# A change to a kernel

A Trainium2 kernel in raw Bass. Each change is traced through the code before it is run; then its result is given, and at the end why.

## The inputs

From the reference program:

~~~python
D_MODEL = 1024
BATCH = 1
SEQ = 1024
DEPTH = 1
D_MIX = D_MODEL
ATT_HEADS = 8
ATT_KV_HEADS = 2
ATT_HEAD_DIM = D_MIX // 16
ATT_WIDTH = ATT_HEADS * ATT_HEAD_DIM
ATT_KV_WIDTH = ATT_KV_HEADS * ATT_HEAD_DIM
WINDOW = 128
MLSTM_HEADS = 4
MLSTM_WIDTH = D_MIX - ATT_WIDTH
MLSTM_HEAD_DIM = MLSTM_WIDTH // MLSTM_HEADS
MLSTM_CHUNK = 64
QK_CONV_WIDTH = 4
IN_COLS = ATT_WIDTH + 2 * ATT_KV_WIDTH + 4 * MLSTM_WIDTH + 2 * MLSTM_HEADS
X_HEADS = 4
X_HEAD_DIM = D_MODEL // X_HEADS
MEM_LEN = 256
D_FF = 2816
FFN_CONV_WIDTH = 3
RMS_EPS = 1e-6
NEG_BIG = -1e30
CHUNK = 64
HEAD_DIM = 64
D_RWKV = 512
D_ATT = 512
D_MIX_2 = D_RWKV + D_ATT
N_RWKV_HEADS = D_RWKV // HEAD_DIM
N_ATT_HEADS = D_ATT // HEAD_DIM
LORA_W = 64
LORA_A = 64
N_LEFT_CHUNKS = 8
BAND = (N_LEFT_CHUNKS + 1) * CHUNK
REL_CLIP = 128
N_REL = CHUNK + REL_CLIP
GN_EPS = 64e-5
D_SHIFT = 4 * D_RWKV + LORA_W + LORA_A
D_IN = D_SHIFT + 4 * D_ATT
_drawn_inputs = setup_inputs
def setup_inputs(seed=0):
    out = dict(first_inputs(seed))
    for name, value in second_inputs(seed + 1).items():
        if name != "x":
            out[name + "_2"] = value
    return out
def setup_inputs(seed=0):
    import zlib
    import numpy as np
    out = dict(_drawn_inputs(seed))
    spreads = {}
    factors = {'norm_mix_g': 6.933,
     'conv_qk_b': 41.621,
     'attn_sinks': 38.528,
     'norm_xattn_g': 8.0,
     'norm_mem_g': 8.0,
     'norm_ffn_g': 3.826,
     'conv_ffn_b': 5.488,
     'norm_final_g': 2.873,
     'b_ada_2': 4.604,
     'w2_2': 5.276,
     'k_k_2': 200.0,
     'k_a_2': 17.404,
     'lnx_g_2': 12.647,
     'lnx_b_2': 64.0,
     'q_norm_g_2': 22.724,
     'k_norm_g_2': 22.964,
     'rel_bias_2': 30.922}
    for name, (base, spread) in spreads.items():
        noise = np.random.default_rng([zlib.crc32(name.encode()), seed]).standard_normal(out[name].shape)
        drawn = base * np.exp(spread * noise) if base else spread * noise
        out[name] = jnp.asarray(drawn.astype(out[name].dtype))
    for name, factor in factors.items():
        out[name] = (out[name] * factor).astype(out[name].dtype)
    return out
~~~

## The kernel

This version passes the check below. Parts that the changes do not touch are left out, as marked.

~~~python
from contextlib import ExitStack
import concourse.bass as bass
from concourse import mybir
F32 = mybir.dt.float32
F32R = mybir.dt.float32r
TOTAL = 52736
ALU = mybir.AluOpType
ACT = mybir.ActivationFunctionType
AX = mybir.AxisListType
MUL, ADD, SUB, MAX, MIN = ALU.mult, ALU.add, ALU.subtract, ALU.max, ALU.min
EH = 0.6065306597126334
SC = 0.25 * 128.0 ** -0.5
NSLOT = 4
# ... lines 14 to 17 left out
    at = 0
# ... lines 19 to 22 left out
NCOLS = _lay(COLS, [("g_mix", 8), ("g_x", 8), ("g_mem", 8), ("g_ffn", 8), ("g_fin", 8), ("g_n2", 8), ("c", 8),
                    ("b_ada", 24), ("convw", 32), ("convb", 8), ("fw", 66), ("fb", 22), ("mu", 17), ("w0", 4),
                    ("a0", 4), ("kk", 4), ("ka", 4), ("rk", 4), ("qng", 1), ("kng", 1), ("bg", 1), ("gmin", 1), ("gexp", 1)])
NROWS = _lay(ROWS, [("sinks", 8), ("lng", 512), ("lnb", 512)])
NCST = _lay(CST, [("I", 128), ("ones", 128), ("bo", 2), ("mst", 128), ("selh", 512), ("selp", 512)])
NSMALL = 800 + -(NCOLS + NROWS + NCST) % 16
X0 = NCOLS + NROWS + NCST + 32 + NSMALL
PIECES = [X0, 8192, 2048 * NSLOT, 16384, (TOTAL - X0 - 32768) // 16 * 16]
G0 = X0 + 8192
W0 = G0 + NSLOT * 2048
# ... lines 33 to 35 left out
        self.take, self.sems, self.n, self.value, self.marks, self.strict = take, {}, {}, {}, {}, False
# ... lines 37 to 40 left out
    def on(self, name, *event, by=1):
        self.n[name] = self.n.get(name, 0) + by
        assert self.value.setdefault((name, *event), self.n[name]) == self.n[name], (name, event)
        return self.sem(name), by
    def also(self, name, *event):
        assert self.value.setdefault((name, *event), self.n[name]) == self.n[name], (name, event)
    def at(self, name, *event):
        assert not self.strict or (name, *event) in self.value, (name, event)
        return self.sem(name), self.value.get((name, *event), 1)
    def mark(self, engine, name):
        self.marks[engine, name] = {n: v for n, v in self.n.items() if n.endswith("." + engine)}
# ... lines 52 to 69 left out
    def wait_ge(self, sem, value):
        if self.seen.get(id(sem), 0) < value:
            self.seen[id(sem)] = value
            self.eng.wait_ge(sem, value)
# ... lines 74 to 76 left out
        self.free = [[i, [], 0.0] for i in items]
    def take(self):
        return tuple(self.free.pop(0)[0:2])
    def give(self, item, *events):
        self.free.append([item, list(events), 0.0])
        Places.given.append(self.free[-1])
    def soonest(self, n, never):
        return self.free[n - 1][2] if len(self.free) >= n else never
def v3(ap, k):
    return ap.rearrange("p (k n) -> p k n", k=k)
# ... lines 87 to 100 left out
class Memory:
    def __init__(self, nc, ctx, d):
        self.SB, self.SR, self.d = [], [], d
        for i, n in enumerate(PIECES):
            with nc.sbuf_tensor(f"SB{i}", [128, n], F32) as t:
                self.SB.append(t)
            self.SR.append(ctx.enter_context(nc.sbuf_tensor(f"SR{i}", [128, n], F32R)))
# ... lines 108 to 111 left out
        at = 0
# ... lines 113 to 118 left out
        self.I = self.cs("I")
# ... lines 120 to 129 left out
    def f32(self, a, n):
        return self.seen(self.SB, a, n)
# ... lines 132 to 135 left out
    def col(self, name, i=0, n=1):
        o = COLS[name][0] + i
        return self.fixed["cols"][:, o:o + n]
# ... lines 139 to 144 left out
    def pair(self, b):
        return self.PS[:, 1024 * b:1024 * b + 1024]
    def bank(self, b):
        return self.PS[:, 512 * b:512 * b + 512]
    def parts(self, a, b, n=512):
        hi, lo = ([self.f32r(o + k * n, n) for k in range(8)] for o in (a, b))
        fhi, flo = ([self.f32(o + k * n, n) for k in range(8)] for o in (a, b))
        return hi, lo, fhi, flo, self.f32(a, 8 * n)
# ... lines 153 to 161 left out
    def first(self):
        work, f32, small = self.work, self.f32, self.small
        self.xh = [[f32(X0 + 4096 * h + 512 * k, 512) for k in range(8)] for h in range(2)]
        self.xs = [[self.XT[:, k, 512 * h:512 * h + 512] for k in range(8)] for h in range(2)]
        self.aqT, self.akT = v3(work(8192, 4096), 4), work(12288, 1024)
        self.avt = v3(work(13312, 1024), 8)
        self.mqk = [work(14336 + 1024 * m, 1024) for m in range(8)]
        self.mva = work(22528, 4128).rearrange("p (t h e) -> p t h e", t=8, h=4)
        self.mo = v3(work(26656, 4096), 4)
        self.pads_m = [work(30752, 516), work(31268, 516)]
        self.tmp = work(31784, 512)
# ... lines 173 to 183 left out
        self.XA = [self.akT, work(13312, 1024)]
        self.Cb = [v3(work(31784, 516), 4), v3(work(6144, 516), 4)]
        self.hbuf = [work(0, 1024), work(1024, 1024)]
        self.memT = [work(28672 + 256 * k, 256) for k in range(8)]
# ... lines 188 to 193 stand in the diff
        self.HM = self.parts(W0 + 30720, W0 + 28672, 256)
        self.H2 = [self.HB, self.HA]
        self.pads_f = [work(6144, 514), work(6658, 514)]
        place = [W0 + (16384 + 1024 * m if m < 16 else 1024 * (m - 16)) for m in range(22)]
# ... lines 198 to 209 left out
        self.av = [f32(G0 + 2048 * u + 1024 * i, 1024) for u in (2, 3) for i in range(2)]
# ... lines 211 to 218 left out
        self.lo, self.hsq = work(31746, 512), work(32258, 512)
# ... lines 220 to 233 left out
        hs = lambda h: slice(512 * h, 512 * h + 512)
# ... lines 235 to 237 left out
class Job:
    def __init__(self, name, w, c0, cn, count, src, ready, step, drain, N=512, K=8, cut=8, rows=128, dst=None,
                 view=None, func=ACT.Copy, scale=1.0, wait=(), half=0, base=0):
        self.name, self.w, self.c0, self.cn, self.count, self.src, self.ready = name, w, c0, cn, count, src, ready
        self.step, self.drain, self.N, self.K, self.cut, self.rows, self.dst = step, drain, N, K, cut, rows, dst
        self.view, self.func, self.scale, self.half, self.base = view or (lambda ps: ps), func, scale, half, base
        self.wait = wait if callable(wait) else lambda t: list(wait)
        self.staged, self.aside = {}, dst == "aside"
        if self.aside:
            self.dst, self.wait = (lambda t: self.staged[t][0]), (lambda t: self.staged[t][1])
class Norm:
    def __init__(self, src, ready, gain, parts, free=(), T=512, bias=None, to=None, extra=()):
        self.src, self.ready, self.gain, self.hi, self.lo, self.sq = src, ready, gain, parts[0], parts[1], parts[2]
        self.to, self.squares = to or parts[3], parts[4]
        self.split, self.free, self.T, self.bias, self.extra = to is None, list(free), T, bias, list(extra)
class Scaling:
    def __init__(self, src, ready, free, col, dst, at, l2=False, late=()):
        self.src, self.ready, self.free, self.col, self.at = src, ready, list(free), col, at
        self.dst, self.l2, self.late = dst, l2, list(late)
def normed(tag):
    return lambda k: [("rms.v", "lo", tag, k)]
def tables(m):
    d, jobs = m.d, {}
    def job(name, *a, **k):
        jobs[name] = Job(name, *a, **k)
    hs = lambda h: slice(512 * h, 512 * h + 512)
    UP = lambda e, name: [("upto", e, name)]
# ... lines 265 to 280 stand in the diff
        job(f"q{h}", d["wq"], 0, 128, 8, m.H2[h], normed(f"x{h}"), "copy", "gemm.a",
            dst=lambda t, h=h: m.qx[:, t, hs(h)], wait=UP("pe", "kv0"))
        job(f"o{h}", d["wo"], 0, 128, 8, m.H2[h], lambda k, h=h: [("cross.v", "lo", n) for n in range(4 * h, 4 * h + 4)],
            "add", "gemm.v", dst=lambda t, h=h: m.xs[h][t], half=h,
            wait=lambda t, h=h: [("gemm.v", "ev", f"out{h}", t)])
        job(f"ug{h}", d["w_up"], 0, 128, 22, m.HB, normed(f"ffn{h}"), "conv_f", "gemm.a", half=h,
            dst=lambda t: m.gf[t], wait=UP("pe", "down0" if h else "o1"))
        job(f"uu{h}", d["w_up"], 2816, 128, 22, m.HB, normed(f"ffn{h}"), "up", "gemm.v", half=h)
        job(f"down{h}", d["w_down"], 0, 128, 8, (m.ghi, m.glo), lambda k, h=h: [("ffn.v", "lo", h, k)], "add",
            "gemm.v", K=22, dst=lambda t, h=h: m.xs[h][t], half=h,
            wait=lambda t, h=h: [("gemm.v", "ev", f"o{h}", t)])
        w, src, ok = d["w_in2"], m.H2[h], normed(f"n2{h}")
        job(f"av{h}2", w, 3200, 512, 4, src, ok, "copy", "gemm.a", half=h, dst="aside")
        for j in range(4):
            for name, c0, step, drain in (("bq", 2176, "copy", "gemm.a"), ("bk", 2688, "copy", "gemm.a"),
                                          ("bg", 3712, "swish", "gemm.v")):
                job(f"{name}{h}{j}", w, c0 + 128 * j, 128, 1, src, ok, step, drain, cut=1, half=h, dst="aside")
        for name, c0, count, dst, base in (("lo", 2048, 1, [[m.lo], [m.lo]], 16), ("r", 0, 4, m.rr, 0), ("k", 512, 4, m.kk, 4),
# ... lines 299 to 301 left out
            else:
                job(f"{name}{h}", w, c0, 128, count, src, ok, "shift", "gemm.a", cut=1 if h else 2, half=h, base=base,
                    wait=([("pre.pe", "kn", 3)] if name in "kv" else UP("pe", "gemm0")) if h else UP("pe", "down1"),
                    dst=lambda t, dst=dst, h=h: dst[h][t])
        job(f"fin{h}", d["w_out2"], 0, 128, 8, m.OP2[h], lambda k, h=h: [("fin.v", "lo", h, k)], "out", "gemm.v",
            cut=8 if h else 2, half=h)
    job("kx", d["wkv"], 0, 128, 8, m.HM, normed("mem"), "copy", "gemm.a", N=256, dst=lambda t: m.kx[:, t, :],
        wait=UP("pe", "kv0"))
    for c in range(2):
        job(f"vx{c}", d["wkv"], 1024 + 512 * c, 512, 2, m.HM, normed("mem"), "copy", "gemm.a",
            dst=lambda t, c=c: m.vx[:, t, 512 * c:512 * c + 512], wait=UP("pe", "kv0"))
    col = lambda name: lambda k: m.col(name, k)
# ... lines 314 to 320 stand in the diff
                   [*mldone, ("upto", "a", "parts"), ("upto", "v", "parts")]),
        "x1": Norm(m.xs[1], added("out1"), col("g_x"), m.HA, UP("pe", "kv0")),
        "ffn0": Norm(m.xs[0], added("o0"), col("g_ffn"), m.HB, UP("pe", "o0")),
        "ffn1": Norm(m.xs[1], added("o1"), col("g_ffn"), m.HB, UP("pe", "up0")),
    }
    for h in range(2):
        free = UP("pe", ("up1", "down1")[h])
        norms[f"fin{h}"] = Norm(m.xs[h], added(f"down{h}"), col("g_fin"), m.H2[h], free, to=m.xs[h])
# ... lines 329 to 344 left out
def chain(*streams):
    rest = []
    for g in streams:
        ended = False
        while not ended:
            steps, ended = advance(g)
            if isinstance(steps, float):
                yield steps
                continue
            rest += steps
            if not ended:
                yield rest
                rest = []
    return rest
def staggered(units, depth):
    units, live = list(units), []
# ... lines 361 to 385 left out
def work(step):
# ... lines 387 to 415 left out
    if name[:6] == "gates_":
        return {"gates_f": [("pe", 1.8), ("a", 1.2)], "gates_log": [("a", 4.0), ("v", 0.7)],
                "gates_scan": [("v", 4.6)], "gates_max": [("v", 2.8)], "gates_exp": [("a", 1.1), ("v", 2.4), ("a", 2.1)],
# ... lines 419 to 425 stand in the diff
        "rms_rcp": [("v", 3.4)], "hs_sq": [("a", 0.65)],
        "hs_sum": [("pe", 0.9)], "hs_fin": [("v", 0.2), ("a", 1.5), ("v", 0.2)], "hs_t": [("pe", 0.45), ("v", 0.7)],
        "hs_o": [("pe", 0.86), ("v", 0.75)], "lora_t": [("a", 1.9)], "lora": [("pe", 0.9), ("a", 0.75), ("a", 0.75)],
# ... lines 429 to 438 left out
class Order:
    def __init__(self, m):
        self.m = m
        self.jobs, self.norms, self.heads = tables(m)
# ... lines 443 to 445 left out
        self.busy, self.now, self.done = dict.fromkeys(("pe", "v", "a", "g"), 0.0), 0.0, set()
        self.pairs, self.banks = Places([0, 1]), Places([4, 5, 6, 7])
# ... lines 448 to 450 left out
    def emit(self, *steps):
        self.steps += steps
    def run(self, g):
        ended = False
        while not ended:
            steps, ended = advance(g)
            self.steps += steps
# ... lines 458 to 466 left out
    def flow(self, main, *sides):
        sides = [[self.busy["pe"], i, g, False] for i, g in enumerate(sides)]
        live = sides + ([[0.0, len(sides), main, True]] if main else [])
        while live:
            pe = self.busy["pe"]
            s = min(live, key=lambda s: (max(s[0], pe), s[1]))
            self.now = max(s[0], pe)
            Places.given = []
            try:
                steps = next(s[2])
            except StopIteration as e:
                live.remove(s)
                steps = e.value or []
            if isinstance(steps, float):
                s[0] = steps
                if s[3] or len(live) == 1:
                    self.busy["pe"] = max(pe, min(steps, *[x[0] for x in live if x is not s] or [steps]))
                continue
            end = late = ready = 0.0 if s[3] else self.now
            for step in steps:
                if step[0] == "slab" and not self.slabs[step[1]][5]:
                    self.steps.append(step)
                    continue
                chained = step[0][:3] == "ev_" or step[0] == "hs_sum"
                self.steps.append(step)
                late = max(late, self.placed(step, end if chained else ready))
                if step[0] not in ("pre_x", "pre_add", "pre_i"):
                    end = late
            for x in Places.given:
                x[2] = max([self.busy.get(e[0].split(".")[-1], late) for e in x[1]], default=late)
            if not s[3]:
                s[0] = end + 0.2
    def room(self, *needs):
# ... lines 500 to 504 left out
    def after(self, *names):
        while not self.done.issuperset(names):
            yield self.now + 0.5
    def mark(self, name):
        self.steps.append(("mark", name))
    def slab(self, w, k0, kn, c0, cn, parts=True):
        self.slabs.append((w, k0, kn, c0, cn, parts))
        return len(self.slabs) - 1
# ... lines 513 to 524 left out
    def drained(self, j, t, b, q):
        self.banks.give(b, (j.drain, "ev", j.name, t))
        if j.aside:
            i, free = self.stage.take()
            j.staged[t] = (self.m.staging[i], free, i)
            if j.name[:2] not in ("bq", "bk"):
                event = {"shift": ("shift.a", "silu") if j.name[0] == "g" else ("shift.v", "o")}.get(j.step, (j.drain, "ev"))
                self.store(i, j, t, *event, j.name, t)
        if j.step in ("conv_m", "conv_f", "shift"):
            self.conv += 1
            if j.step == "conv_m":
                self.pending += [("conv_t", j, t), ("conv_o", j, t)]
            return ("ev_" + j.step, j, t, b, q, self.conv - 1)
        return ("ev_" + j.step, j, t, b, q)
    def gemmT(self, name, first=0, count=None):
# ... lines 540 to 558 left out
    def gemmN(self, name):
# ... lines 560 to 570 left out
        for t in range(j.count):
            while j.aside and not self.stage.free:
                yield steps or self.now + 0.5
                steps = self.stored(True)
            steps.append(self.drained(j, t, got[t][0], q))
        self.done.add(name)
        yield steps
    def rms(self, tag, room=lambda *needs: ()):
        n = self.norms[tag]
        yield [("rms_sq", tag)]
        yield [("rms_add", tag, 0)]
        yield [("rms_add", tag, 1), ("rms_add", tag, 2)]
        yield from room((self.banks, 1))
        b, free = self.banks.take()
        self.banks.give(b, ("rms.v", "mean", tag))
        yield [("rms_sum", tag, b, free)]
        yield from room((self.pairs, 1))
        b, free = self.pairs.take()
        steps = [("rms_rcp", tag, b, free)]
        for k in range(8):
            steps.append(("rms_out", tag, k, b))
            if k % 2 and k < 7:
                yield steps
                steps = []
        self.pairs.give(b, ("rms.v", "o", tag, 7))
        self.done.add(tag)
        return steps
    def ada(self):
        for i in range(12):
            while self.tile < 5 + 3 * i:
                yield self.now + 0.5
            yield from self.room((self.banks, 2))
            b, free = self.banks.take()
            q = self.slab(self.m.d["w_ada"], 0, 8, 256 * i, 256, False)
            self.banks.give(b, ("ada.v", "row", i))
            yield [("slab", q), ("ada_mm", i, b, free, q)]
            yield from self.room((self.banks, 1))
            b, free = self.banks.take()
            self.banks.give(b, ("ada.v", "mod", i))
            yield [("ada_t", i, b, free)]
        self.done.add("ada")
        yield [("ada_end",)]
# ... lines 613 to 617 left out
        b, free = self.pairs.take()
# ... lines 619 to 628 left out
        b, free = self.pairs.take()
# ... lines 630 to 634 left out
        b, free = self.banks.take()
# ... lines 636 to 639 left out
    def windows(self, units):
        while units:
            yield from self.window(*units.pop(0))
    def attended(self):
        yield from self.after(*[("win", u) for u in range(16)])
        self.done.add("att")
        yield [("mark", "att")]
    def gate_logs(self):
        for h in range(2):
            yield from self.after(f"gate{h}", "ha")
            yield [("gates_log", h)]
    def gates(self):
        yield from self.after("g")
        yield from self.room((self.pairs, 1))
        b, free = self.pairs.take()
        self.pairs.give(b, ("gates.v", "m"))
        yield [("gates_f", b, free)]
        yield [("gates_scan", b)]
        yield [("gates_max",)]
        yield [("gates_exp",)]
        yield from self.room((self.banks, 1))
        b, free = self.banks.take()
        self.banks.give(b, ("gates.v", "mc"))
        yield [("gates_t", b, free)]
        self.done.add("gates")
    def mlstm(self, *heads):
        for h in heads:
# ... lines 667 to 676 left out
            for c in range(8):
                yield from self.room((self.banks, 1 + (c < 7)))
                b, free = self.banks.take()
                b2, free2 = self.banks.take() if c < 7 else (None, None)
                if c < 7:
                    self.banks.give(b2, ("ml.v", "C", h, c))
                yield [("ml_c", h, c, b, free, b2, free2)]
                self.banks.give(b, ("ml.v", "h", h, c))
                yield [("ml_h", h, c, b)]
            yield from self.room((self.pairs, 1))
# ... lines 687 to 692 stand in the diff
            self.P.give(i, ha)
        for i in range(2):
            self.PT.give(i, ha)
        self.done.add("ha")
        yield [("mark", "ha"), ("alibi",)]
        yield from self.after("mix1")
    def flagged(self, name, *steps):
        self.done.add(name)
        yield list(steps)
    def cross(self, n):
        b, free = self.pairs.take()
# ... lines 704 to 707 left out
        b, free = self.pairs.take()
# ... lines 709 to 712 left out
        b, free = self.pairs.take()
# ... lines 714 to 727 left out
    def head_norm(self, tag, places):
# ... lines 729 to 731 left out
        b, bfree = places.take()
# ... lines 733 to 737 left out
        b, free = places.take()
# ... lines 739 to 752 left out
        before = f"qk{h}{j - 1}" if j else "qk03" if h else "kk0"
# ... lines 754 to 779 left out
        banks = [(2 * got[a * (n > 3)][0] + a * (n < 4), got[a * (n > 3)][1]) for a in range(2)]
        p = [self.P.take() for _ in range(2)]
        st = self.stat()
        for i, (b, free) in enumerate(got):
# ... lines 784 to 822 left out
        b, free = places.take()
# ... lines 824 to 889 left out
        b, free = P8.take()
# ... lines 891 to 941 left out
    def opens(self):
# ... lines 943 to 953 left out
        self.done.add("open")
    def split_pairs(self):
        self.eight = Places([])
        for _ in range(2):
            i, free = self.pairs.take()
            for b in range(2):
# ... lines 960 to 976 stand in the diff
        self.mark("parts")
        self.run(T("out0"))
        self.emit(("mem_load",))
        self.together(T("out1"), chain(self.rms("mem"), self.rms("x0")))
        self.mark("kv0")
        self.together(chain(T("kx"), N("vx0"), N("vx1")), self.rms("x1"))
        self.mark("kv")
# ... lines 984 to 1012 left out
        self.pairs, self.P, self.PT = Places([]), Places([]), Places([])
        units = [(j, n) for j in range(4) for n in range(8)]
# ... lines 1015 to 1018 left out
        self.banks = self.eight
        for i, free, _ in self.pairs.free:
# ... lines 1021 to 1028 left out
def tensor_program(pe, w, m, S, o):
    on, at, bank, pair, cs = S.on, S.at, m.bank, m.pair, m.cs
# ... lines 1031 to 1033 left out
    def mm(j, b, free, q, ka, kb):
        _, k0, kn, _, cn, _ = o.slabs[q]
        out = bank(b)[0:j.rows, 0:j.N]
        whi, wlo = m.slot_hi(q % NSLOT, kn, cn), m.slot_lo(q % NSLOT, kn, cn)
        hi, lo = j.src[0:2]
# ... lines 1039 to 1050 left out
    def mmN(j, got, q, ka, kb):
        _, k0, kn, _, cn, _ = o.slabs[q]
        whi, wlo = m.slot_hi(q % NSLOT, kn, cn), m.slot_lo(q % NSLOT, kn, cn)
        w.wait_ge(*at("split.v", q))
        for t, (b, free) in enumerate(got):
# ... lines 1056 to 1060 left out
            for k in range(ka, kb):
                hi, lo = j.src[0][k][:, sl], j.src[1][k][:, sl]
# ... lines 1063 to 1068 left out
    def rms_sum(tag, b, free):
# ... lines 1070 to 1075 left out
    def ada_mm(n, b, free, q):
        view = m.slot_raw(q % NSLOT, 8, 256)
        w.wait_ge(*at(f"slot{q % NSLOT}", q))
        w.wait_ge(*at("ada.a", "c"))
# ... lines 1080 to 1086 left out
    def ada_t(n, b, free):
        ps = half(n % 2)
        w.wait_ge(*at("ada.v", "row", n))
        for e in S.each(free):
            w.wait_ge(*e)
        pe.matmul(bank(b)[ps, 0:4], m.arow, m.I[:, 0:128:32], start=True, stop=True).then_inc(*on("ada.pe", "t", n))
    def win_s(n, jp, b, free, p, pfree, st):
# ... lines 1094 to 1101 stand in the diff
            for a in range(2):
                i = pe.matmul(s[:, 2 * a + jj, 0:W], m.aqT[64 * a:64 * a + 64, 2 * jp + jj, n * 128:(n + 1) * 128],
                              m.akT[64 * a:64 * a + 64, (n + 1) * 128 - W:(n + 1) * 128], start=True, stop=True)
        i.then_inc(*on("win.pe", "s", n, jp))
    def win_t(n, jp, b, free, p, q, qfree):
        nk = 2 if n else 1
        P = v3(m.Pv[p], 4)
# ... lines 1109 to 1134 left out
    def gates_f(b, free):
# ... lines 1136 to 1146 left out
        for q, (src, ready) in enumerate(((c1, ("gates.v", "c1")), (iR, ("gates.a", "ws")), (fR, ("gates.a", "em")))):
# ... lines 1148 to 1278 left out
        for _, free in banks:
# ... lines 1280 to 1324 left out
        half = cp // 4
# ... lines 1326 to 1447 left out
    do = dict(mark=lambda name: S.mark("pe", name), mm=mm, mmN=mmN, rms_sum=rms_sum, ada_mm=ada_mm, ada_t=ada_t, win_s=win_s,
# ... lines 1449 to 1457 left out
def vector_program(v, w, m, S, o):
    on, at, bank, pair, small = S.on, S.at, m.bank, m.pair, m.small
    split = [0]
    def slab(q):
        limit = min(q + 3, o.wall if q < o.wall else len(o.slabs))
        while split[0] < limit:
            p = split[0]
            split[0] += 1
            _, _, kn, _, cn, parts = o.slabs[p]
            if parts:
                a = G0 + 2048 * (p % NSLOT)
# ... lines 1469 to 1474 stand in the diff
        for e in S.each(j.wait(t)):
            w.wait_ge(*e)
        v.tensor_scalar(j.dst(t), bank(b)[0:8, :], m.col("bg")[0:8, :], None, ADD).then_inc(
            *on("gemm.v", "ev", j.name, t))
    def ev_add(j, t, b, q):
        w.wait_ge(*at("gemm.pe", q))
        for e in S.each(j.wait(t)):
            w.wait_ge(*e)
        v.tensor_tensor(j.dst(t), bank(b), j.dst(t), ADD).then_inc(*on("gemm.v", "ev", j.name, t))
    def ev_swish(j, t, b, q):
        w.wait_ge(*at("gemm.a", "tanh", j.name, t))
        v.scalar_tensor_tensor(out=j.dst(t), in0=j.dst(t), scalar=1.0, in1=bank(b), op0=ADD, op1=MUL).then_inc(
            *on("gemm.v", "ev", j.name, t))
    def conv(j, t, c, K, pads, weight, bias, tail):
        pad, out, first = pads[c % 2], j.dst(t), K - 1
        if j.half:
            w.wait_ge(*at("conv.v", "tail", j.name[:-1] + "0", t))
            v.tensor_copy(pad[:, 0:first], tail).then_inc(*on("conv.v", "head", j.name, t))
# ... lines 1493 to 1507 left out
    def ev_conv_m(j, t, b, q, c):
# ... lines 1509 to 1519 left out
        v.tensor_tensor(g, bank(b), g, MUL).then_inc(*on("gemm.v", "ev", j.name, t))
        w.wait_ge(*at("ffn.a", "hi", j.half, t))
        v.tensor_tensor(m.glo[t], g, m.ghi[t].bitcast(F32), SUB).then_inc(*on("ffn.v", "lo", j.half, t))
# ... lines 1523 to 1548 left out
    def rms_add(tag, i):
        n = o.norms[tag]
        part = lambda k, c: n.squares[:, k * n.T:(k + c) * n.T]
        if i < 2:
            w.wait_ge(*at("rms.a", "sq", tag, 4 * i + 3))
            v.tensor_tensor(part(4 * i, 2), part(4 * i, 2), part(4 * i + 2, 2), ADD).then_inc(*on("rms.v", "add", tag, i))
        else:
            w.wait_ge(*at("rms.v", "add", tag, 1))
            v.tensor_tensor(part(0, 2), part(0, 2), part(4, 2), ADD).then_inc(*on("rms.v", "add4", tag))
            w.wait_ge(*at("rms.v", "add4", tag))
            v.tensor_tensor(part(0, 1), part(0, 1), part(1, 1), ADD).then_inc(*on("rms.v", "add", tag, 2))
    def rms_sum(tag, b, free):
        n = o.norms[tag]
        w.wait_ge(*at("rms.pe", "sum", tag))
        v.tensor_scalar(n.sq[0], bank(b)[:, 0:n.T], 1.0 / 1024, 1e-6, MUL, ADD).then_inc(*on("rms.v", "mean", tag))
    def rms_rcp(tag, b, free):
        n = o.norms[tag]
        w.wait_ge(*at("rms.a", "root", tag))
# ... lines 1567 to 1572 stand in the diff
            w.wait_ge(*at("rms.a", "hi", tag, i))
            v.tensor_tensor(n.lo[i], n.to[i], n.hi[i].bitcast(F32), SUB).then_inc(*on("rms.v", "lo", tag, i))
        w.wait_ge(*at("cols", 0))
        w.wait_ge(*at("rms.v", "inv", tag))
        for e in S.each([*n.free, *n.extra]):
            w.wait_ge(*e)
        v.scalar_tensor_tensor(out=n.to[k], in0=n.src[k], scalar=n.gain(k), in1=pair(b)[:, 0:n.T], op0=MUL,
                               op1=MUL).then_inc(*on("rms.v", "o", tag, k))
# ... lines 1581 to 1584 left out
    def ada_mm(n, b, free, q):
        w.wait_ge(*at("gemm.pe", q))
        if n:
            w.wait_ge(*at("ada.pe", "t", n - 1))
        v.tensor_copy(m.arow, bank(b)[:, 0:64]).then_inc(*on("ada.v", "row", n))
    def ada_t(n, b, free):
# ... lines 1591 to 1642 left out
    def gates_scan(b):
        iR, _, bR, mR, c1, wi = m.R
# ... lines 1645 to 1727 left out
        hi, lo = m.MX[h][0:2]
# ... lines 1729 to 1734 left out
        mx, nm, sm, _ = stats(st, 4)
# ... lines 1736 to 1756 left out
        v.tensor_tensor(crossed(1, n), h8(pair(b)), crossed(0, n).bitcast(F32), SUB).then_inc(*on("cross.v", "lo", n))
# ... lines 1758 to 1883 left out
    def pre_kn(cp, got):
        KN = m.per[cp % 2]["KN"]
# ... lines 1886 to 1908 left out
    def pre_turn(cp, l, got):
        w.wait_ge(*at("pre.pe", "turn", cp, l))
        for a in range(2):
            T = heads(m.per[cp % 2]["KN"][:, 0:512], a)
            w.wait_ge(*(at("pre.v", "T", cp, l - 1, a) if l else at("pre.v", "T", cp)))
            v.tensor_tensor(T, h4(bank(got[a][0])[:, 0:256]), T, ADD).then_inc(*on("pre.v", "T", cp, l, a))
# ... lines 1915 to 1960 left out
    def seq_var(cp):
        st = small[:, 672 + 16 * (cp % 2):688 + 16 * (cp % 2)]
        w.wait_ge(*at("seq.a", "sq", cp))
# ... lines 1964 to 1966 left out
    def seq_norm(cp):
        y, st = m.ych[cp % 2], small[:, 672 + 16 * (cp % 2):688 + 16 * (cp % 2)]
        w.wait_ge(*at("seq.a", "root", cp))
        v.reciprocal(st[:, 8:16], st[:, 8:16]).then_inc(*on("seq.v", "v3", cp))
        w.wait_ge(*at("seq.v", "v3", cp))
# ... lines 1972 to 1975 left out
        v.tensor_tensor(m.rr4[cp // 4][:, :, chunk(cp, 0, 128)], h4(bank(b)), h4(m.ggb[cp % 2]), MUL).then_inc(
            *on("seq.v", "yr", cp))
    def fin_part(h, k, mark):
# ... lines 1979 to 1985 stand in the diff
              ml_e=ml_e, ml_q=ml_q, ml_s=ml_s, ml_c=ml_c, ml_h=ml_h, ml_o=ml_o, win_p=win_p, mix_parts=mix_parts, cross_s=cross_s,
              cross_t=cross_t, cross_o=cross_o, hs_fin=hs_fin, hs_t=hs_t, hs_o=hs_o, band_s=band_s,
# ... lines 1988 to 1990 left out
    for name, *args in o.steps:
        if name in do:
            do[name](*args)
def scalar_program(a, w, m, S, o):
    on, at, bank, pair, small = S.on, S.at, m.bank, m.pair, m.small
    split = [0]
    def load():
        for name in ("cst", "cols", "rows"):
            a.dma_start(m.fixed[name], m.d[name]).then_inc(*on(name, 0, by=16))
    def slab(q):
        limit = min(q + 3, o.wall if q < o.wall else len(o.slabs))
        while split[0] < limit:
            p = split[0]
            split[0] += 1
            _, _, kn, _, cn, parts = o.slabs[p]
            if parts:
                at_ = G0 + 2048 * (p % NSLOT)
                w.wait_ge(*at(f"slot{p % NSLOT}", p))
                a.activation(m.f32r(at_ + 1024, kn * cn), m.f32(at_, kn * cn), ACT.Copy).then_inc(*on("split.a", p))
    def ev_copy(j, t, b, q):
        w.wait_ge(*at("gemm.pe", q))
        for e in S.each(j.wait(t)):
            w.wait_ge(*e)
        src = j.view(bank(b)[0:j.rows, 0:j.cn if j.cn != 128 or j.name.startswith("av") else j.N])
        a.activation(j.dst(t), src, j.func, scale=j.scale).then_inc(*on("gemm.a", "ev", j.name, t))
    def ev_swish(j, t, b, q):
        w.wait_ge(*at("gemm.pe", q))
        for e in S.each(j.wait(t)):
            w.wait_ge(*e)
        a.activation(j.dst(t), bank(b), ACT.Tanh, scale=0.5).then_inc(*on("gemm.a", "tanh", j.name, t))
    def ev_conv_m(j, t, b, q, c):
        w.wait_ge(*at("gemm.pe", q))
# ... lines 2023 to 2030 stand in the diff
    def ev_conv_f(j, t, b, q, c):
        w.wait_ge(*at("gemm.pe", q))
        for e in S.each([("conv.v", "pad", "u", c - 2)] if c > 1 else [("upto", "pe", "o1")]):
            w.wait_ge(*e)
        a.activation(m.pads_f[c % 2][:, 2:514], bank(b), ACT.Copy).then_inc(*on("gemm.a", "ev", j.name, t))
        w.wait_ge(*at("conv.v", "tap", j.name, t, 2))
        a.activation(j.dst(t), j.dst(t), ACT.Silu).then_inc(*on("conv.a", "silu", j.name, t))
    def ev_up(j, t, b, q):
        w.wait_ge(*at("gemm.v", "ev", j.name, t))
        a.activation(m.ghi[t], m.gf[t], ACT.Copy).then_inc(*on("ffn.a", "hi", j.half, t))
    def ev_shift(j, t, b, q, c):
# ... lines 2042 to 2044 left out
        a.activation(m.pads_s[c % 2][:, 1:513], bank(b), ACT.Copy).then_inc(*on("gemm.a", "ev", j.name, t))
# ... lines 2046 to 2052 left out
    def rms_sq(tag):
# ... lines 2054 to 2060 left out
    def rms_sum(tag, b, free):
# ... lines 2062 to 2064 left out
    def rms_out(tag, k, b):
# ... lines 2066 to 2073 left out
    def ada_c():
# ... lines 2075 to 2098 left out
    def gates_f(b, free):
# ... lines 2100 to 2119 left out
        a.activation(fR, mR, ACT.Exp, scale=-1.0).then_inc(*on("gates.a", "em"))
# ... lines 2121 to 2149 left out
        mx, nm, sm, _ = stats(st, 4)
# ... lines 2151 to 2160 left out
        hi = v3(m.f32r(W0 + (0 if n // 4 else 8192), 4096), 8)[:, :, 128 * (n % 4):128 * (n % 4) + 128]
# ... lines 2162 to 2170 left out
        a.activation(m.hsq, s.src[j], ACT.Square, scale=s.col(j) if s.l2 else 1.0).then_inc(*on("hs.a", "sq", tag, j))
# ... lines 2172 to 2181 left out
    def band_x(j, n, a_, p, st):
        P = m.Pv3[p][:, 0:128 * min(5, n + 1)]
        _, nm, sm, _ = stats(st, 2)
# ... lines 2185 to 2209 left out
        a.activation(C, B, ACT.Exp, scale=EH).then_inc(*on("prep.a", "6", half, j))
        w.wait_ge(*at("prep.v", "5", half, j))
        a.activation(B, B, ACT.Exp, scale=-EH).then_inc(*on("prep.a", "7", half, j))
        a.activation(A, A, ACT.Exp, scale=-EH).then_inc(*on("prep.a", "8", half, j))
# ... lines 2214 to 2233 left out
    def seq_u(cp, par, b, free):
# ... lines 2235 to 2238 left out
        a.activation(m.Us[ps, :], bank(b)[ps, :], ACT.Copy).then_inc(*on("seq.a", "u", cp, par))
    def seq_sq(cp):
# ... lines 2241 to 2243 left out
        a.activation(m.Zt, m.ych[cp % 2], ACT.Square).then_inc(*on("seq.a", "sq", cp))
# ... lines 2245 to 2247 left out
        a.activation(st[:, 8:16], st[:, 8:16], ACT.Sqrt).then_inc(*on("seq.a", "root", cp))
    def fin_part(h, k, mark):
        for e in ("pe", "v", "a"):
# ... lines 2251 to 2257 stand in the diff
              cross_s=cross_s, cross_t=cross_t, cross_o=cross_o, hs_sq=hs_sq, hs_fin=hs_fin, band_x=band_x,
              band_t=band_t, lora_t=lora_t, lora=lora, prep_a=prep_a, pre_x=pre_x, pre_v=pre_v,
              seq_u=seq_u, seq_sq=seq_sq, seq_var=seq_var, fin_part=fin_part)
    for name, *args in o.steps:
        if name in do:
            do[name](*args)
def gpsimd_program(g, w, m, S, o):
    on, at = S.on, S.at
    def load():
# ... lines 2267 to 2292 left out
    do = dict(mark=lambda name: S.mark("g", name), load=load, prep_a=prep_a, prep_b=prep_b, seq_gain=seq_gain)
    for name, *args in o.steps:
        if name in do:
            do[name](*args)
def sync_program(sp, w, m, S, o):
# ... lines 2298 to 2307 stand in the diff
            p = fetched[0]
            fetched[0] += 1
            wt, k0, kn, c0, cn, _ = o.slabs[p]
            if p >= NSLOT:
                w.wait_ge(*at("gemm.pe", p - NSLOT))
            if p >= o.wall:
                w.wait_ge(*at("band.pe", *{o.wall: ("s", 2, 7), o.wall + 1: ("s", 3, 7)}.get(p, ("o", 3, 7))))
            src = wt[k0 * 128:(k0 + kn) * 128, c0:c0 + cn].rearrange("(k p) n -> p k n", p=128)
            sp.dma_start(m.slot_raw(p % NSLOT, kn, cn), src).then_inc(*on(f"slot{p % NSLOT}", p, by=16))
    def alibi():
        for e in S.upto("pe", "ha"):
            w.wait_ge(*e)
        sp.dma_start(m.alib, d["alibi"]).then_inc(*on("alib", 0, by=16))
    def gates_f(b, free):
        for e in S.upto("pe", "g"):
            w.wait_ge(*e)
        sp.dma_start(m.R[5], d["reset128"]).then_inc(*on("rs128", 0, by=16))
# ... lines 2325 to 2347 left out
        for name, to, what in (("lw", m.lw, "lora"), ("rs64", m.rs64, "reset64"), ("m2", m.m2, "m2")):
# ... lines 2349 to 2375 left out
    def band_load(j):
# ... lines 2377 to 2383 left out
        for i, name in enumerate(("bq", "bk")):
            for h in range(2):
                sp.dma_start(m.atts[j % 2][i][:, 512 * h:512 * h + 512], m.aside(name, h, j)[:, 0, :]).then_inc(
                    *on(f"bl{j % 2}", name, h, j, by=16))
        for h in range(2):
            sp.dma_start(m.yaT[:, j, 512 * h:512 * h + 512], m.aside("bg", h, j)[:, 0, :]).then_inc(
                *on(f"bl{j % 2}", "bg", h, j, by=16))
        sp.dma_start(v3(m.BTs[j % 2], 2), v3(d["band"][:, 1280 * j:1280 * j + 1280], 2)).then_inc(
            *on(f"bl{j % 2}", j, by=16))
    def back(h):
        for e in ("pe", "v", "a", "g"):
            for x in S.upto(e, "rec"):
                w.wait_ge(*x)
        for k in range(8):
            sp.dma_start(m.back[h][k], m.spilled[:, k, 512 * h:512 * h + 512]).then_inc(*on(f"back{h}", k, by=16))
# ... lines 2399 to 2405 stand in the diff
        if name in do:
            do[name](*args)
PROGRAMS = (tensor_program, vector_program, scalar_program, gpsimd_program, sync_program)
def build(nc, d):
    with ExitStack() as ctx:
        m = Memory(nc, ctx, d)
        S = Signals(lambda name: ctx.enter_context(nc.semaphore(name.replace(".", "_"))))
# ... lines 2413 to 2418 left out
        def _(eng):
            tensor_program(eng, Once(eng), m, S, o)
        @block.vector
        def _(eng):
            vector_program(eng, Once(eng), m, S, o)
        @block.scalar
        def _(eng):
            scalar_program(eng, Once(eng), m, S, o)
        @block.gpsimd
        def _(eng):
            gpsimd_program(eng, Once(eng), m, S, o)
        @block.sync
        def _(eng):
            sync_program(eng, Once(eng), m, S, o)
def host_layout(inputs):
# ... lines 2434 to 2479 left out
    ok = (dist >= 0) & (dist < 128)
    alibi = np.concatenate([np.where(ok, -slopes[h] * dist, -1e30) for jp in range(2)
# ... lines 2482 to 2497 left out
    hi = (p[:, None] >= 64)
# ... lines 2499 to 2528 left out
~~~

## The check

Each version is built for the chip and then run in the instruction-level simulator with its race detector on. The run must end, and the outputs must be finite and agree with the reference within bounds. A version can fail by a data race, a semaphore race, a deadlock, NaN or inf, wrong values, a read of memory that it has not written, or a refusal by the build. The simulator fills memory that was never written with NaN and refuses most reads of bytes that still belong to an earlier tile. The race detector takes semaphore waits and drains, with what follows from them, as order. Queue order serves between TensorE's matmuls and transposes, except in the row-tile case below; on another engine it does not order a compute instruction's write after an earlier compute instruction's read, whatever the distance. It also counts as data races, when nothing orders them, two engines on one PSUM bank and 32-partition quadrant, reads included; two matmuls from different row tiles of one tiling mode into one bank and quadrant; and two Pool instructions in which different Q7 cores both read or both write the same 16 partitions, the cores being counted from each operand's start partition. A wait on an engine's compute instruction covers its earlier compute instructions. Most reads of SBUF or PSUM bytes last written under another tensor's name are refused, padding included.

## Change 1, to the kernel above

~~~diff
--- before.py
+++ after.py
@@ -188,6 +188,7 @@
         self.qx, self.kx, self.vx = v3(work(16384, 8192), 8), v3(work(24576, 2048), 8), v3(work(26624, 2048), 2)
         self.Pv2, self.PTv2 = [work(28672, 1024), work(29696, 1024)], [work(30720, 1024), work(31744, 1024)]
         self.mixs = tiles(self.aqT) + self.mqk[0:4]
+        self.RAW = self.parts(W0 + 18432, W0 + 14336)
         self.HA0, self.HX = self.parts(W0 + 4096, W0), self.parts(X0, X0 + 4096)
         self.MX = [self.parts(W0 + 18432, W0 + 18432 + 4096), self.parts(W0, W0 + 4096)]
         self.HB, self.HA = self.parts(W0 + 8192, W0 + 8192 + 4096), self.parts(W0, W0 + 4096)
@@ -265,16 +266,17 @@
     for h in range(2):
         src, ok = (m.HA0, m.HX)[h], normed(f"mix{h}")
         w = d["w_in"]
-        job(f"aq{h}", w, 0, 128, 4, src, ok, "copy", "gemm.a", scale=0.125, dst=lambda t, h=h: m.aqT[:, t, hs(h)])
-        job(f"ak{h}", w, 512, 128, 1, src, ok, "copy", "gemm.a", dst=lambda t, h=h: m.akT[:, hs(h)])
+        first = (src, ok, "copy", "gemm.a") if h else (m.RAW, lambda k: [("raw.v", "lo", k)], "scaled", "gemm.v")
+        job(f"aq{h}", w, 0, 128, 4, *first, scale=0.125, dst=lambda t, h=h: m.aqT[:, t, hs(h)])
+        job(f"ak{h}", w, 512, 128, 1, *first, dst=lambda t, h=h: m.akT[:, hs(h)])
         job(f"av{h}", w, 640, 128, 4, src, ok, "copy", "gemm.a", dst=lambda t, h=h: m.avt[:, 4 * h + t, :])
         job(f"gate{h}", w, 2816, 8, 1, src, ok, "gate", "gemm.v", rows=8, dst=lambda t, h=h: m.gate8[h],
             wait=UP("pe", "ha") if h else [])
-        job(f"mqk{h}", w, 768, 128, 8, src, ok, "conv_m", "gemm.a", cut=2, half=h,
+        job(f"mqk{h}", w, 768, 128, 8, src, ok, "conv_m", "gemm.a", cut=2, half=h, wait=[] if h else UP("pe", "raw"),
             dst=lambda t, h=h: m.mqk[t][:, hs(h)])
         job(f"mv{h}", w, 1792, 512, 4, src, ok, "copy", "gemm.a", view=lambda ps: h4(ps),
             dst=lambda t, h=h: m.mva[:, 4 * h + t, :, 0:128])
-        job(f"mo{h}", w, 2304, 128, 4, src, ok, "copy", "gemm.a", cut=2, func=ACT.Tanh, scale=0.5,
+        job(f"mo{h}", w, 2304, 128, 4, *first, cut=2, func=ACT.Tanh, scale=0.5,
             dst=lambda t, h=h: m.mo[:, t, hs(h)])
         job(f"out{h}", d["w_out"], 0, 128, 8, m.MX[h], lambda k, h=h: [("mix.v", "lo", h, k)], "add", "gemm.v",
             cut=4 if h else 8, dst=lambda t, h=h: m.xs[h][t], wait=lambda t: [("x", 7)], half=h)
@@ -314,7 +316,7 @@
     mldone = [("upto", e, "ml") for e in ("pe", "v", "a")]
     added = lambda name: lambda k: [("gemm.v", "ev", name, k)]
     norms = {
-        "mix0": Norm(m.xh[0], lambda k: [("xh0", 0)], col("g_mix"), m.HA0),
+        "mix0": Norm(m.xh[0], lambda k: [(f"xp{k // 2}", 0)], col("g_mix"), m.HA0),
         "mix1": Norm(m.xh[1], lambda k: [("xh1", 0)], col("g_mix"), m.HX, UP("v", "mix0")),
         "mem": Norm(m.memT, lambda k: [("mem", 0)], col("g_mem"), m.HM, mldone, T=256),
         "x0": Norm(m.xs[0], added("out0"), col("g_x"), m.HB,
@@ -419,7 +421,7 @@
                 "gates_t": [("pe", 2.6), ("v", 0.3)]}[name]
     return {
         "slab": [("a", 1.05), ("v", 1.22)], "ev_copy": [("a", 0.6)], "ev_swish": [("a", 0.6), ("v", 0.75)],
-        "ada_mm": [("pe", 1.0), ("v", 0.2)], "ada_t": [("pe", 0.1), ("v", 0.1)], "ev_gate": [("v", 0.7)], "ev_conv_m": [("a", 0.6), ("v", 2.9)],
+        "ada_mm": [("pe", 1.0), ("v", 0.2)], "ada_t": [("pe", 0.1), ("v", 0.1)], "ev_gate": [("v", 0.7)], "ev_scaled": [("v", 0.75), ("a", 0.3)], "ev_conv_m": [("a", 0.6), ("v", 2.9)],
         "conv_t": [("a", 0.65)], "conv_o": [("v", 0.7)],
         "ev_add": [("v", 0.7)], "ev_out": [("v", 0.75)], "rms_sq": [("a", 5.0)], "rms_add": [("v", 1.25)],
         "rms_sum": [("pe", 0.9), ("v", 0.7), ("a", 1.9)],
@@ -687,6 +689,19 @@
             b, free = self.pairs.take()
             self.pairs.give(b, ("ml.v", "mix", h))
             yield [("ml_o", h, b, free)]
+    def begun(self):
+        j, held = self.jobs["aq0"], []
+        p, free = self.pairs.take()
+        for t in range(4):
+            b, bfree = self.banks.take()
+            q = self.slab(j.w, 0, 8, j.c0 + 128 * t, 128)
+            self.tile += 1
+            held.append((j, t, b, q))
+            yield [("slab", q), ("mm", j, b, bfree, q, 0, 8), *([("rms_sum", "mix0", 2 * p, free)] if t == 1 else [])]
+        self.pairs.give(p, ("rms.v", "o", "mix0", 7))
+        yield [("rms_rcp", "mix0", p, []), *[self.drained(*x) for x in held], *[("rms_out", "mix0", k, p) for k in range(8)],
+               ("mark", "mix0"), ("ada_c",), ("load_x1",)]
+        self.done.update(("aq0", "normed"))
     def opened(self):
         ha = ("upto", "pe", "ha")
         for i in range(3):
@@ -960,17 +975,16 @@
                 self.eight.give(2 * i + b, *free)
     def compose(self):
         self.emit(("load",))
-        self.run(self.rms("mix0"))
-        self.emit(("ada_c",))
-        self.mark("mix0")
+        for k in range(8):
+            self.emit(("raw", k), *[("rms_add", "mix0", i) for i in {5: [0], 7: [1, 2]}.get(k, [])])
+        self.busy.update(pe=14.0, v=25.0, a=24.0)
         T, N = self.gemmT, self.gemmN
-        proj_a = lambda h: chain(T(f"aq{h}"), T(f"ak{h}"), N(f"av{h}"))
-        proj_m = lambda h: chain(T(f"gate{h}"), T(f"mqk{h}"), N(f"mv{h}"), T(f"mo{h}"))
         self.P, self.PT = Places([]), Places([])
         units = [(n, jp) for n in range(8) for jp in range(2)]
-        self.flow(chain(proj_a(0), proj_m(0), self.opened(), proj_a(1), self.flagged("a1"), proj_m(1),
+        self.flow(chain(self.begun(), T("ak0"), T("mo0"), self.flagged("raw", ("mark", "raw")), N("av0"), T("gate0"), T("mqk0"), N("mv0"),
+                        self.opened(), T("aq1"), T("ak1"), N("av1"), self.flagged("a1"), T("gate1"), T("mqk1"), N("mv1"), T("mo1"),
                         self.flagged("g", ("mark", "g"))),
-                  self.gates(), self.gate_logs(), self.ada(), self.rms("mix1", self.room), *[self.windows(units) for _ in range(3)], self.attended(),
+                  self.gates(), self.gate_logs(), self.ada(), chain(self.after("normed"), self.rms("mix1", self.room)), *[self.windows(units) for _ in range(3)], self.attended(),
                   self.mlstm(0, 2), self.mlstm(1, 3))
         self.mark("ml")
         self.emit(("x_again",), ("mix_parts", 0), ("mix_parts", 1))
@@ -1094,8 +1108,8 @@
         W = 256 if n else 128
         s = v3(pair(b), 4)
         for h in (0, n // 4):
-            w.wait_ge(*at("gemm.a", "ev", f"ak{h}", 0))
-        w.wait_ge(*at("gemm.a", "ev", f"aq{n // 4}", 2 * jp + 1))
+            w.wait_ge(*at(o.jobs[f"ak{h}"].drain, "ev", f"ak{h}", 0))
+        w.wait_ge(*at(o.jobs[f"aq{n // 4}"].drain, "ev", f"aq{n // 4}", 2 * jp + 1))
         for e in S.each(free):
             w.wait_ge(*e)
         for jj in range(2):
@@ -1469,6 +1483,23 @@
                 w.wait_ge(*at("split.a", p))
                 v.tensor_tensor(m.f32r(a, kn * cn), m.f32(a, kn * cn), m.f32r(a + 1024, kn * cn).bitcast(F32),
                                 SUB).then_inc(*on("split.v", p))
+    def raw(k):
+        hi, lo, _, to, _ = m.RAW
+        def low(i):
+            w.wait_ge(*at("raw.a", "hi", i))
+            v.tensor_tensor(lo[i], to[i], hi[i].bitcast(F32), SUB).then_inc(*on("raw.v", "lo", i))
+        w.wait_ge(*at("cols", 0))
+        w.wait_ge(*at(f"xp{k // 2}", 0))
+        v.tensor_scalar(to[k], m.xh[0][k], m.col("g_mix", k), None, MUL).then_inc(*on("raw.v", "g", k))
+        if k:
+            low(k - 1)
+        if k == 7:
+            low(7)
+    def ev_scaled(j, t, b, q):
+        w.wait_ge(*at("gemm.pe", q))
+        w.wait_ge(*at("raw.v", "inv"))
+        v.scalar_tensor_tensor(out=j.dst(t), in0=bank(b), scalar=j.scale, in1=m.tmp, op0=MUL, op1=MUL).then_inc(
+            *on("gemm.v", "ev", j.name, t))
     def ev_gate(j, t, b, q):
         w.wait_ge(*at("gemm.pe", q))
         w.wait_ge(*at("cols", 0))
@@ -1567,6 +1598,9 @@
         for e in S.each(free):
             w.wait_ge(*e)
         v.reciprocal(pair(b)[:, 0:n.T], n.sq[0]).then_inc(*on("rms.v", "inv", tag))
+        if tag == "mix0":
+            w.wait_ge(*at("rms.v", "inv", tag))
+            v.tensor_copy(m.tmp, pair(b)[:, 0:512]).then_inc(*on("raw.v", "inv"))
     def rms_out(tag, k, b):
         n = o.norms[tag]
         def low(i):
@@ -1979,7 +2013,7 @@
         hi, lo = m.OP2[h]
         w.wait_ge(*at("fin.a", "hi", h, k))
         v.tensor_tensor(lo[k], m.src2[h][k], hi[k].bitcast(F32), SUB).then_inc(*on("fin.v", "lo", h, k))
-    do = dict(mark=lambda name: S.mark("v", name), slab=slab, ev_gate=ev_gate, ev_add=ev_add, ev_swish=ev_swish,
+    do = dict(mark=lambda name: S.mark("v", name), slab=slab, raw=raw, ev_scaled=ev_scaled, ev_gate=ev_gate, ev_add=ev_add, ev_swish=ev_swish,
               ev_conv_m=ev_conv_m, conv_o=conv_o, ev_conv_f=ev_conv_f, ev_up=ev_up, ev_shift=ev_shift, ev_out=ev_out, rms_add=rms_add,
               rms_sum=rms_sum, rms_rcp=rms_rcp, rms_out=rms_out, ada_mm=ada_mm, ada_t=ada_t, ada_end=ada_end, win_s=win_s, win_t=win_t,
               gates_log=gates_log, gates_scan=gates_scan, gates_max=gates_max, gates_exp=gates_exp, gates_t=gates_t,
@@ -2023,8 +2057,19 @@
         if c > 1:
             w.wait_ge(*at("conv.v", "pad", "m", c - 2))
         a.activation(m.pads_m[c % 2][:, 3:515], bank(b), ACT.Copy).then_inc(*on("gemm.a", "ev", j.name, t))
+    def raw(k):
+        hi, n = m.RAW[0], o.norms["mix0"]
+        w.wait_ge(*at(f"xp{k // 2}", 0))
+        a.activation(n.sq[k], n.src[k], ACT.Square).then_inc(*on("rms.a", "sq", "mix0", k))
+        w.wait_ge(*at("raw.v", "g", k))
+        a.activation(hi[k], m.RAW[3][k], ACT.Copy).then_inc(*on("raw.a", "hi", k))
+    def ev_scaled(j, t, b, q):
+        if j.func == ACT.Tanh:
+            w.wait_ge(*at("gemm.v", "ev", j.name, t))
+            a.activation(j.dst(t), j.dst(t), j.func).then_inc(*on("gemm.a", "ev", j.name, t))
     def conv_t(j, t):
         w.wait_ge(*at("conv.v", "tap", j.name, t, 3))
+        w.wait_ge(*at("gemm.v", "ev", "mo0", 3))
         if j.half or t:
             w.wait_ge(*at("conv.v", "o", *((j.name, t - 1) if t else ("mqk0", 7))))
         a.activation(m.tmp, j.dst(t), ACT.Tanh, scale=0.5).then_inc(*on("conv.a", "tanh", j.name, t))
@@ -2251,7 +2296,7 @@
             for x in S.upto(e, mark):
                 w.wait_ge(*x)
         a.activation(m.OP2[h][0][k], m.src2[h][k], ACT.Copy).then_inc(*on("fin.a", "hi", h, k))
-    do = dict(mark=lambda name: S.mark("a", name), load=load, slab=slab, ev_copy=ev_copy, ev_swish=ev_swish,
+    do = dict(mark=lambda name: S.mark("a", name), load=load, slab=slab, raw=raw, ev_scaled=ev_scaled, ev_copy=ev_copy, ev_swish=ev_swish,
               ev_conv_m=ev_conv_m, conv_t=conv_t, ev_conv_f=ev_conv_f, ev_up=ev_up, ev_shift=ev_shift, ev_out=ev_out, rms_sq=rms_sq,
               rms_sum=rms_sum, rms_out=rms_out, ada_c=ada_c, win_x=win_x, win_t=win_t, win_o=win_o, gates_f=gates_f,
               gates_log=gates_log, gates_exp=gates_exp, ml_x=ml_x, ml_k=ml_k, ml_c=ml_c, mix_parts=mix_parts,
@@ -2298,10 +2343,12 @@
     on, at, d = S.on, S.at, m.d
     fetched = [0]
     def load():
-        for h in range(2):
-            sp.dma_start(v3(m.f32(X0 + 4096 * h, 4096), 8),
-                         d["xT"][:, 512 * h:512 * h + 512].rearrange("(k p) n -> p k n", p=128)).then_inc(
-                *on(f"xh{h}", 0, by=16))
+        for i in range(4):
+            sp.dma_start(v3(m.f32(X0 + 1024 * i, 1024), 2),
+                         d["xT"][256 * i:256 * i + 256, 0:512].rearrange("(k p) n -> p k n", p=128)).then_inc(*on(f"xp{i}", 0, by=16))
+    def load_x1():
+        sp.dma_start(v3(m.f32(X0 + 4096, 4096), 8), d["xT"][:, 512:1024].rearrange("(k p) n -> p k n", p=128)).then_inc(
+            *on("xh1", 0, by=16))
     def slab(q):
         limit = min(q + 4, o.wall if q < o.wall else len(o.slabs))
         while fetched[0] < limit:
@@ -2399,7 +2446,7 @@
     def end():
         w.wait_ge(*at("out", 1, 7))
         sp.nop()
-    do = dict(mark=lambda name: S.mark("sp", name), load=load, slab=slab, alibi=alibi, gates_f=gates_f,
+    do = dict(mark=lambda name: S.mark("sp", name), load=load, load_x1=load_x1, slab=slab, alibi=alibi, gates_f=gates_f,
               x_again=x_again, mem_load=mem_load, spill=spill, consts=consts, store=store, g_load=g_load,
               load_av=load_av, band_load=band_load, back=back, end=end)
     for name, *args in o.steps:
~~~

### Trace

1. Hunks, in order.
 - Memory: `RAW = parts(W0+18432, W0+14336)`, hi at the first address, lo at the second.
 - tables: aq0, ak0, mo0 read RAW, step "scaled", drain gemm.v; mqk0 gains a wait; mix0 waits on xp0..xp3.
 - Cost table: `ev_scaled`.
 - `begun`: four aq0 tiles, the mix0 norm's tail, mark mix0, ada_c, load_x1.
 - compose: eight raw steps, rms_add in between; new order of jobs.
 - win_s: waits follow each job's drain.
 - Vector: `raw`, `ev_scaled`, a copy of the inverse root to `m.tmp`.
 - Scalar: `raw`, `ev_scaled`, a wait in conv_t.
 - Sync: four xp loads of [128,2,512], and load_x1.

2. Does RAW cross a piece of SBUF or meet a live buffer? Piece 3 covers W0..W0+16384, the next starts there. The lo tiles start at 14336+512k: k=3 ends at 16384, k=4 begins there, so no tile straddles. hi is 18432..22528, wholly in the last piece, so the 4096-wide view that `parts` also forms fits. Neighbours: avt ends at 14336, mva begins at 22528, HA0 is 0..8192, aqT 8192..12288. Of the buffers live in this phase only mqk (14336..22528) overlaps, which leaves the reuse to test.

3. Can mqk0 be written while RAW is read? The order is begun, ak0, mo0, mark raw, av0, gate0, mqk0. The conv lines that use `j.wait` are left out. The printed chain serves without them: scalar `ev_conv_m` waits `gemm.pe` of the mqk0 tile and fills the pad, whose taps give mqk. That TensorE instruction follows every RAW matmul, and a wait on it covers earlier ones. RAW's elementwise readers precede those matmuls through `raw.v lo`. Ordered.

4. `raw` by hand.
 - k=0: vector waits cols and xp0, writes to[0] as x·g; scalar writes sq[0], waits `raw.v g 0`, writes hi[0].
 - k=1: vector writes to[1], then low(0) waits `raw.a hi 0` and writes lo[0] over to[0].
 - k=7: low(6), then low(7), so all eight lo exist.
 Scalar's read of to[i] precedes its hi increment, so the overwrite is ordered, and vector's own write of to[i] is covered through the scalar wait. `to` is `flo`, written and read under SB; lo is rewritten under SR before the matmul reads it. No cycle: scalar k needs only g k, vector k needs hi k-1.

5. Do the sums see all squares? After raw 5, add 0 waits sq 3 and reads tiles 0..3. After raw 7, add 1 waits sq 7; add 2 waits add 1, which also covers add 0. The squares are at HA0's hi area, apart from RAW. Closed.

6. PSUM in `begun`. aq0 takes banks 4..7. The pair p is 0 at first take, and `rms_sum` gets 2*p = bank 0, `rms_rcp` pair 0, whose first 512 columns are again bank 0. Is an empty free list for the reciprocal enough? Mean reads bank 0 after `rms.pe sum`; the reciprocal waits `rms.a root`, and root works on the sq[0] that mean wrote, so the write follows the read through another engine. The lines of scalar's root wait are left out, though the norm used it already. p returns with `rms.v o mix0 7`, after the last reader.

7. Can slots deadlock here? Vector slab(0) splits 0,1,2; slab(1) splits 3; slab(2) splits 4, whose load waits `gemm.pe 0`; slab(3) splits 5, needing `gemm.pe 1`. Between slab(1) and slab(2) vector does the mean, needing TensorE's sum, which stands after mm 0 and mm 1. Those need splits 0 and 1, already passed. mm 2 and mm 3 need splits 2 and 3. Scalar's root stands before its slab(2) and needs the mean, which vector does before its own slab(2). No loop.

8. `ev_scaled`: one PSUM input and `m.tmp` from SBUF, an SBUF output; legal on VectorE, as the Trainium skill's PSUM page allows one PSUM tensor input. Is the value right? The matmul of x·g scaled by each token's inverse root is the normed product, tokens along the columns; scale is 0.125 for aq, 1 for ak, 0.5 for mo. mo's Tanh then runs with unit scale in place after `gemm.v ev`, and emits `gemm.a ev mo0 t` for old consumers.

9. `m.tmp` is work(31784,512), just after pads_m's end at 31784. It is written after `rms.v inv` and read after `raw.v inv`. conv_t overwrites it on scalar: it waits `gemm.v ev mo0 3`, and mo0 is the last scaled job, so every scaled read is done. So the overwrite of tmp is ordered.

10. Who still waits for `gemm.a` of aq0 or ak0? win_s was the printed reader and now uses `o.jobs[...].drain`. The bank's release also uses `j.drain`, so ak0's matmuls wait on the vector evacuation. Other readers, if any, are in lines left out.

11. xh[0] is reused by mix1, whose HX hi lies at X0. Its free list is `UP("v","mix0")`; mark mix0 now stands after the eight rms_out steps. Scalar's square reads are covered because vector waited sq 7. mix1 starts only after "normed", which is set after that list was yielded. load_x1 fills X0+4096..8192, which nothing wrote before, and mix1 waits xh1.

12. The loads: piece i holds chunks 2i and 2i+1 from rows 256i..256i+255, at X0+1024i; raw waits xp{k//2}. For k=7 that is xp3, rows 896..1023. Right.

13. Scheduling: ada needs tile ≥ 5, and begun counts four, so ada_mm follows ada_c in the list. Sides polled first at 14.0 hold no banks, since gates, mlstm and mix1 await flags. `placed` must accept ada_c and load_x1; the end of `work`'s table is left out, though alibi and mark already go through flow.

14. Weighing: no fault was found. The riskiest access is RAW's region under mqk0, closed by the PE order behind `gemm.pe`; next is tmp, whose overwrite follows scalar's wait for `gemm.v ev mo0 3`. What remains is in unprinted consumers. The forecast is a pass.

Verdict before the run: it passes the check (chance of passing: 77 in 100).

### Result

The version passed the check.

## Why change 1 passed

A near version failed with a semaphore race:

~~~text
SemaphoreRace: Activation (I-19391) waits for semaphore $154 xh0 >= 16, which can be met by SP (I-22236) (incremented it to 16) and also by SP (I-22239) (incremented it to 64): on hardware the wait may pass after either.
~~~

From that version to this one (the hunks that bear on the fault; 7 others are left out):

~~~diff
--- before.py
+++ after.py
@@ -317,5 +317,5 @@
     added = lambda name: lambda k: [("gemm.v", "ev", name, k)]
     norms = {
-        "mix0": Norm(m.xh[0], lambda k: [("xh0", k // 2)], col("g_mix"), m.HA0),
+        "mix0": Norm(m.xh[0], lambda k: [(f"xp{k // 2}", 0)], col("g_mix"), m.HA0),
         "mix1": Norm(m.xh[1], lambda k: [("xh1", 0)], col("g_mix"), m.HX, UP("v", "mix0")),
         "mem": Norm(m.memT, lambda k: [("mem", 0)], col("g_mem"), m.HM, mldone, T=256),
@@ -2054,11 +2060,15 @@
     def raw(k):
         hi, n = m.RAW[0], o.norms["mix0"]
-        w.wait_ge(*at("xh0", k // 2))
+        w.wait_ge(*at(f"xp{k // 2}", 0))
         a.activation(n.sq[k], n.src[k], ACT.Square).then_inc(*on("rms.a", "sq", "mix0", k))
         w.wait_ge(*at("raw.v", "g", k))
         a.activation(hi[k], m.RAW[3][k], ACT.Copy).then_inc(*on("raw.a", "hi", k))
+    def ev_scaled(j, t, b, q):
+        if j.func == ACT.Tanh:
+            w.wait_ge(*at("gemm.v", "ev", j.name, t))
+            a.activation(j.dst(t), j.dst(t), j.func).then_inc(*on("gemm.a", "ev", j.name, t))
     def conv_t(j, t):
         w.wait_ge(*at("conv.v", "tap", j.name, t, 3))
-        w.wait_ge(*at("gemm.v", "ev", "ak0", 0))
+        w.wait_ge(*at("gemm.v", "ev", "mo0", 3))
         if j.half or t:
             w.wait_ge(*at("conv.v", "o", *((j.name, t - 1) if t else ("mqk0", 7))))
@@ -2287,5 +2297,5 @@
                 w.wait_ge(*x)
         a.activation(m.OP2[h][0][k], m.src2[h][k], ACT.Copy).then_inc(*on("fin.a", "hi", h, k))
-    do = dict(mark=lambda name: S.mark("a", name), load=load, slab=slab, raw=raw, ev_copy=ev_copy, ev_swish=ev_swish,
+    do = dict(mark=lambda name: S.mark("a", name), load=load, slab=slab, raw=raw, ev_scaled=ev_scaled, ev_copy=ev_copy, ev_swish=ev_swish,
               ev_conv_m=ev_conv_m, conv_t=conv_t, ev_conv_f=ev_conv_f, ev_up=ev_up, ev_shift=ev_shift, ev_out=ev_out, rms_sq=rms_sq,
               rms_sum=rms_sum, rms_out=rms_out, ada_c=ada_c, win_x=win_x, win_t=win_t, win_o=win_o, gates_f=gates_f,
~~~

The place most easily broken is the split load of the first input half. `load` now issues four DMAs, and vector and scalar `raw` begin on chunk 0 while the others are in flight. This version gives each piece its own semaphore, `on(f"xp{i}", 0, by=16)`, and each reader waits `at(f"xp{k // 2}", 0)`. Each of those semaphores gets one increment of 16, so the wait can be met by one DMA only.

The near version waited `at("xh0", k // 2)`, so all its pieces were counted on one semaphore; its own `load` line is among the hunks left out. The message shows the shared count: Activation waits for `xh0 >= 16`, which SP I-22236 meets (to 16) and SP I-22239 also meets (to 64). Four pieces of 16 make 64, so these are likely the first and the last piece.

The rule comes from the message and from the DMA page of the Trainium skill: DMAs finish independently, and with two in flight on one semaphore a wait can pass before the awaited one has landed, so each in-flight buffer that is awaited by itself needs its own. The near version also lacks scalar's `ev_scaled`, which runs mo0's Tanh, and differs in conv_t's wait, besides the hunks left out; its message speaks to neither `ev_scaled` nor conv_t's wait.

The trace in hindsight. The forecast was right. The deciding place is step 12, yet it checked only rows, addresses and which `xp` a chunk waits for ("Right") and never asked which DMA can meet the wait; step 1's "xp0..xp3" names the four semaphores without the reason.

Step 9 holds: mo0 follows ak0 in the chain, and conv_t waits `gemm.v ev mo0 3`. Step 7's slab counts agree with limit q+3.

Steps 3, 6, 10 and 13 rested on left-out lines: the conv taps, scalar's root wait, other readers of aq0 and ak0, and the end of the cost table. The pass settles those doubts for the build and the simulator; a chip run is not run.

To carry over. When one DMA is split into several whose pieces are awaited separately, check that each piece in flight has its own semaphore; a rising count on a shared one is safe only where each increment that a wait does not count is ordered after that wait or after the increments that it counts.
